# Two-layer transformer trunk: convolution, Fourier mixing, windowed attention, squared-ReLU MLPs

A Trainium2 kernel in Tile, and a series of changes to it. Each change is traced through the code, then its result is given.

The kernel keeps the activations of 1024 latent and 256 context tokens in SBUF as `xT` and handles them in the three chunks of `CHUNKS`. Weights and activations are split into a high and a low part of type `F32R`, and `mm3` adds three products per `kt` into a PSUM bank of tag `ps`, of which there are eight. Most weights arrive through `wraw` and `wsp` slots in the order of `plan`, while modulation vectors are computed by `ada_quarter` and by fillers run from `tick`. Tile derives the waits from the tiles that instructions share, and `in_order` additionally fixes the traced order on each engine for the opening loads and the opening block.

## The inputs

The reference program's inputs, by name, type and shape:

~~~text
x: float32 [1, 1024, 1024]
c: float32 [1, 1024]
ctx: float32 [1, 256, 1024]
c_ctx: float32 [1024]
ada_w: float32 [2, 1024, 6144]
ada_b: float32 [2, 6144]
norm_mix_g: float32 [2, 1024]
norm_mlp_g: float32 [2, 1024]
mlp_w1: float32 [2, 1024, 4096]
mlp_w2: float32 [2, 4096, 1024]
ab_w_in: float32 [1, 1024, 2048]
ab_conv_w: float32 [1, 3, 512]
ab_w_out: float32 [1, 1024, 1024]
na_w_qkv: float32 [1, 1024, 3072]
na_q_g: float32 [1, 64]
na_k_g: float32 [1, 64]
na_rpb: float32 [1, 16, 15, 31]
na_w_out: float32 [1, 1024, 1024]
~~~

## The kernel

This version passes the check below. Parts that the changes do not touch are left out, as marked.

~~~python
from contextlib import ExitStack, contextmanager
import concourse.bass as bass
import concourse.tile as tile
from concourse import mybir
from concourse.masks import make_identity
from concourse._compat import with_exitstack
F32 = mybir.dt.float32
F32R = mybir.dt.float32r
BF16 = mybir.dt.bfloat16
AF = mybir.ActivationFunctionType
ALU = mybir.AluOpType
AX = mybir.AxisListType
PSUM = bass.MemoryType.PSUM
DRAM = bass.MemoryType.DRAM
P = 128
D = 1024
DT = 8
NLAT = 1024
NCTX = 256
NTOK = NLAT + NCTX
EPS = 1e-6
CHUNKS = [(0, 512, 0), (512, 512, 0), (1024, 256, 1)]
BIG = -1.0e38
def rev(ap2d, hi, lo):
    if lo == 0:
        return ap2d[:, hi::-1]
    return ap2d[:, hi:lo - 1:-1]
@with_exitstack
def trunk(ctx: ExitStack, tc, x_t, cx_t, vecs, cc, ada, ada_t, w_in, w_out_2, w_fold, w_32, mlp_w1, mlp_w2, w_qkv, na_w_out_2, na_w_out_4, bias_pad,
          dft_lat, dft_ctx, dft_ch, att_mask, out):
    nc = tc.nc
    PE, ACT, DVE, POOL, SP = nc.tensor, nc.scalar, nc.vector, nc.gpsimd, nc.sync
    pp = ctx.enter_context(tc.tile_pool(name="pp", bufs=1))
    wp = ctx.enter_context(tc.tile_pool(name="wp", bufs=4))
    psp = ctx.enter_context(tc.tile_pool(name="psp", bufs=8, space=PSUM))
    dr = ctx.enter_context(tc.tile_pool(name="dr", bufs=1, space=DRAM))
    @contextmanager
    def in_order():
        traced = nc.cur_bb.bb.instructions
        start = len(traced)
        yield
        last = {}
        for i in traced[start:]:
            if i.engine in last:
                tc.add_manual_dep(i, last[i.engine], mybir.DependencyInfo(mybir.DependencyClass.NoSync, mybir.DependencyReason.DATA),
                                  reason="in_order")
            last[i.engine] = i.name
    def bank():
        return psp.tile([P, 512], F32, tag="ps", name="ps")
    waiting = []
    fillers = []
    def after(n, fn):
        waiting.append([n, fn])
    def tick(fill=0):
        for w in waiting:
            w[0] -= 1
        while waiting and min(w[0] for w in waiting) <= 0:
            k = min(range(len(waiting)), key=lambda a: waiting[a][0])
            waiting.pop(k)[1]()
        for _ in range(fill):
            if fillers:
                fillers.pop(0)()
    def flush():
        while waiting or fillers:
            tick(1)
    ident = pp.tile([P, P], F32, name="ident")
    make_identity(nc, ident)
    ones = pp.tile([P, P], F32, name="ones")
    POOL.memset(ones, 1.0)
    def warm(n):
        ps = bank()
        for _ in range(n):
            PE.matmul(ps[:, 0:P], lhsT=ones, rhs=ident, start=True, stop=True)
    def transpose(dst, src, rows=P):
        PE.transpose(dst, src, ident[:rows, :rows])
    vec = pp.tile([P, 160], F32, name="vec")
    SP.dma_start(vec, vecs)
    def ada_bias(l):
        return vec[:, 48 * l:48 * l + 48]
    def gain(which, l):
        return vec[:, 96 + 16 * which + 8 * l:96 + 16 * which + 8 * l + 8]
    def conv_tap(w, j):
        return vec[:, 144 + 4 * w + j:144 + 4 * w + j + 1]
    mods = [pp.tile([P, 48, 2], F32, name=f"mods{l}") for l in range(2)]
    gtile = [[pp.tile([P, DT, 2], F32, name=f"g{l}{k}") for k in range(2)] for l in range(2)]
    ctx5 = ExitStack()
    bp = ctx5.enter_context(tc.tile_pool(name="bigp", bufs=1))
    x_all = [(pp if i < 2 else bp).tile([P, DT, w], F32, name=f"xT{i}") for i, (_, w, _) in enumerate(CHUNKS)]
    xT = [[x_all[i][:, d, :] for i in range(3)] for d in range(DT)]
    slot, ntmp = [NTOK], [4]
    def big(name, dt=F32R):
        return bp.tile([P, slot[0]], dt, tag="big", name=name, bufs=24)
    def tmp(dt=F32):
        return bp.tile([P, 512], dt, tag="tmp", name="tmp", bufs=ntmp[0])
    def keep():
        return bp.tile([P, 512], F32, tag="ny", name="ny", bufs=3)
# ... lines 97 to 101 left out
    condT = bp.tile([P, DT, 32], F32, tag="ny", name="condT", bufs=3)
# ... lines 103 to 105 left out
    cond_d = dr.tile([2, D], F32, name="cond_d")
# ... lines 107 to 110 left out
    qk_gain = pp.tile([P, 2], F32, name="qk_gain")
# ... lines 112 to 114 left out
    def ada_issue():
        l, m, kq, dh = ada_next.pop(0)
        raw = wp.tile([P, D], F32, tag="wraw", name="raw", bufs=3)
        SP.dma_start(raw, ada_t[l, m, kq, dh])
        ada_raw.append((l, m, kq, dh, raw))
    def ada_quarter(m, q):
        raws = []
        for k in range(2):
            raw = big("araw", F32)[:, 0:D]
            SP.dma_start(raw.rearrange("p (k n) -> p k n", k=4),
                         ada[m, 4 * k:4 * k + 4, :, 256 * q:256 * q + 256].rearrange("k p n -> p k n"))
            raws.append(raw)
        pa = bank()
        def products():
            for kt in range(DT):
                o = 256 * (kt % 4)
                PE.matmul(pa[32 * (kt % 4):32 * (kt % 4) + 32, 0:256], lhsT=condT[:, kt, :], rhs=raws[kt // 4][:, o:o + 256],
                          start=(kt < 4), stop=(kt >= 4), skip_group_check=True)
        def finish():
            sb = tmp()
            ACT.copy(sb[:, 0:256], pa[:, 0:256])
            pt = bank()
            for j in range(2):
                transpose(pt[:, j * P:j * P + P], sb[:, j * P:j * P + P])
            o = 8 * m + 2 * q
            mm = mods[0][:, o:o + 2, :]
            DVE.tensor_reduce(out=mm, in_=pt[:, 0:256].rearrange("p (j g s) -> p j s g", j=2, g=4)[:, :, 0:2, :], axis=AX.X, op=ALU.add)
            DVE.tensor_tensor(out=mm, in0=mm, in1=ada_bias(0)[:, o:o + 2].unsqueeze(2).broadcast_to([P, 2, 2]), op=ALU.add)
            if m == 1:
                make_gain(0, 0, 2 * q, 2 * q + 2)
        return products, finish
    def make_gain(l, k, d0=0, d1=DT):
        DVE.scalar_tensor_tensor(
            out=gtile[l][k][:, d0:d1, :], in0=mods[l][:, 24 * k + 8 + d0:24 * k + 8 + d1, :], scalar=1.0,
            in1=gain(k, l)[:, d0:d1].unsqueeze(2).broadcast_to([P, d1 - d0, 2]), op0=ALU.add, op1=ALU.mult)
    cond_b = bp.tile([P, 2, 256], F32, name="cond_b")
    junk = bp.tile([P, 256], BF16, name="junk")
    parts = bp.tile([P, 4, DT, 2], F32, name="parts")
    in_cond = []
    def ada_cond(kq):
        if in_cond != [kq]:
            in_cond[:] = [kq]
            SP.dma_start(cond_b, cond_d[:, kq * 256:kq * 256 + 256].unsqueeze(0).broadcast_to([P, 2, 256]))
    def ada_step():
        l, m, kq, dh, raw = ada_raw.pop(0)
# ... lines 160 to 172 left out
    def ada_order(m):
        return [(kq, dh) for kq in (range(4) if m % 2 == 0 else range(3, -1, -1)) for dh in range(2)]
    def ada_last(m):
        return ada_order(m)[-1]
    def ada_filler():
        if ada_raw:
            ada_step()
        if ada_next:
            ada_issue()
            if len(ada_raw) == 1:
                ada_cond(ada_raw[0][2])
    def split_act(dst_hi, dst_lo, src, lo_eng):
        ACT.copy(dst_hi, src)
        lo_eng.tensor_tensor(out=dst_lo, in0=src, in1=dst_hi.bitcast(F32), op=ALU.subtract)
    def pieces(src, n):
        raw = wp.tile([P, D], F32, tag="wraw", bufs=3, name="raw")
        SP.dma_start(raw[:, 0:512 * n], src)
        return parted(raw, n)
    def parted(raw, n):
        ws = []
        for i in range(n):
            w = wp.tile([P, 1024], F32R, tag="wsp", name="wsp")
            split_act(w[:, 0:512], w[:, 512:1024], raw[:, 512 * i:512 * i + 512], POOL)
            ws.append(w)
        return ws
    def folded(src):
        raw = wp.tile([P, D], F32, tag="wraw", bufs=3, name="raw")
# ... lines 200 to 206 left out
    ready = []
    def plan_dense(w, ms):
        plan.append([(w[m], 2) for m in ms])
    def plan_partial(w):
        for m in range(w.shape[0]):
            plan.append([(w[m], 1)])
    def ahead(live):
        while plan and live + sum(len(u) for u in ready) + sum(n for _, n in plan[0]) <= 4:
            ready.append([w for a in plan.pop(0) for w in pieces(*a)])
    def take():
        if not ready:
            ready.append([w for a in plan.pop(0) for w in pieces(*a)])
        u = ready.pop(0)
        ahead(len(u))
        return u
    def mm3(ps, whi, wlo, ahi, alo, first, last):
        PE.matmul(ps, lhsT=whi, rhs=ahi, start=first, stop=False)
        PE.matmul(ps, lhsT=whi, rhs=alo, start=False, stop=False)
        PE.matmul(ps, lhsT=wlo, rhs=ahi, start=False, stop=last)
    def dense(pcs, ci, ahi, alo, ks=(0, DT), ps=None):
        off, w, _ = CHUNKS[ci]
        if ps is None:
            ps = bank()
        for kt in range(*ks):
            pc = pcs[kt // 4]
            q = kt % 4
            mm3(ps[:, :w], pc[:, q * P:q * P + P], pc[:, 512 + q * P:512 + q * P + P],
                ahi[kt][:, off:off + w], alo[kt][:, off:off + w], kt == 0, kt == DT - 1)
        return ps
    def residual(ps, dt, ci, l, k):
        s = CHUNKS[ci][2]
        DVE.scalar_tensor_tensor(out=xT[dt][ci], in0=ps, scalar=mods[l][:, 24 * k + 16 + dt, s:s + 1],
                                 in1=xT[dt][ci], op0=ALU.mult, op1=ALU.add)
    def partial_groups(ahi, alo, l, k, cis, kt, done=None, lag=0):
        nm = 512 // (kt * P)
        n = nm * P
        out_ = []
        state = {}
        def run(m, ci, lo_k, hi_k):
            off, w, _ = CHUNKS[ci]
            if m % nm == 0 and ("m", m // nm) not in state:
                state["m", m // nm] = take()[0]
            pc = state["m", m // nm]
            if (m, ci) not in state:
                state[m, ci] = bank()
            ps = state[m, ci]
            for q in range(lo_k, hi_k):
                o = q * n + (m % nm) * P
                mm3(ps[:, :w], pc[:, o:o + P], pc[:, 512 + o:512 + o + P],
                    ahi[q][:, off:off + w], alo[q][:, off:off + w], q == 0, q == kt - 1)
            if hi_k == kt:
                residual(ps[:, :w], m, ci, l, k)
                if done:
                    done(m, ci)
        order = [(m, ci) for m in range(DT) for ci in cis]
        for i, (m, ci) in enumerate(order):
            if i < lag:
                out_.append(lambda m=m, ci=ci: run(m, ci, 0, kt - 1))
            else:
                if i == lag:
                    for m_, ci_ in order[:lag]:
                        out_.append(lambda m=m_, ci=ci_: run(m, ci, kt - 1, kt))
                out_.append(lambda m=m, ci=ci: run(m, ci, 0, kt))
        return out_
    def rsqrt_newton(v, y, t):
        return [lambda: ACT.activation(y, v, AF.Abs_reciprocal_sqrt),
                lambda: DVE.scalar_tensor_tensor(out=t, in0=y, scalar=-0.5, in1=y, op0=ALU.mult, op1=ALU.mult),
                lambda: DVE.tensor_tensor(out=t, in0=t, in1=v, op=ALU.mult),
                lambda: DVE.scalar_tensor_tensor(out=y, in0=t, scalar=1.5, in1=y, op0=ALU.add, op1=ALU.mult)]
    class Norm:
        def __init__(self, l, k, hi, lo, room=None):
            self.l, self.k, self.hi, self.lo = l, k, hi, lo
            self.acc, self.y = {}, {}
            self.room = room or (lambda ci, which: keep())
        def square(self, dt, ci, eng=DVE):
            w = CHUNKS[ci][1]
            if dt == 0:
                self.acc[ci] = self.room(ci, 0)
                ACT.activation(self.acc[ci][:, :w], xT[dt][ci], AF.Square)
                return
            sq = tmp()
            ACT.activation(sq[:, :w], xT[dt][ci], AF.Square)
            eng.tensor_tensor(out=self.acc[ci][:, :w], in0=self.acc[ci][:, :w], in1=sq[:, :w], op=ALU.add)
        def stat(self, ci, ps=None):
            for step in self.stat_steps(ci, ps):
                step()
        def stat_steps(self, ci, ps=None):
            w = CHUNKS[ci][1]
            if ps is None:
                ps = bank()
                PE.matmul(ps[:, :w], lhsT=ones, rhs=self.acc[ci][:, :w], start=True, stop=True)
            v, y, t = (a[:, :w] for a in (tmp(), self.room(ci, 1), tmp()))
            self.y[ci] = y
            return [lambda: DVE.tensor_scalar(out=v, in0=ps[:, :w], scalar1=1.0 / D, scalar2=EPS, op0=ALU.mult, op1=ALU.add)] + rsqrt_newton(v, y, t)
        def out(self, dt, ci, on_dve=None):
            for step in self.out_steps(dt, ci, on_dve):
                step()
        def out_steps(self, dt, ci, on_dve=None):
            off, w, s = CHUNKS[ci]
            g = gtile[self.l][self.k][:, dt, s:s + 1]
# ... lines 307 to 310 left out
            if dt % 2 == 0 if on_dve is None else on_dve:
                return (lambda: DVE.scalar_tensor_tensor(out=a, in0=x, scalar=g, in1=y, op0=ALU.mult, op1=ALU.mult),
                        lambda: ACT.activation(hs, a, AF.Identity, bias=sh),
                        lambda: DVE.scalar_tensor_tensor(out=ls, in0=a, scalar=sh, in1=hs.bitcast(F32), op0=ALU.add, op1=ALU.subtract))
            def high():
                ACT.activation(a, a, AF.Identity, bias=sh, scale=g)
                ACT.copy(hs, a)
            return (lambda: POOL.tensor_tensor(out=a, in0=x, in1=y, op=ALU.mult), high,
                    lambda: DVE.tensor_tensor(out=ls, in0=a, in1=hs.bitcast(F32), op=ALU.subtract))
        def all_out(self, ci):
            for dt in range(DT):
                self.out(dt, ci)
        def start(self, ci):
            self.stat(ci)
            self.all_out(ci)
    for j in range(1, 4):
        for g in range(3):
            plan_dense(w_in, [4 * g + j])
        if j == 2:
            plan_partial(w_out_2[0])
    for t in range(4):
        plan_dense(w_in, [12 + t])
    plan_partial(w_out_2[1])
    for _ in range(2):
        plan_partial(w_out_2[1])
    def plan_mlp(l):
        for fc in range(8):
            if fc == 0:
                plan_dense(mlp_w1[l], [0, 1])
                plan_dense(mlp_w1[l], [2])
                plan_dense(mlp_w1[l], [3])
            else:
                for f in range(4):
                    plan_dense(mlp_w1[l], [4 * fc + f])
            plan_partial(mlp_w2[l, fc])
            if fc == 7:
                plan_partial(mlp_w2[l, fc])
    plan_mlp(0)
    def load_x(ci):
        off, w, s = CHUNKS[ci]
        src = (x_t[:, off:off + w] if s == 0 else cx_t).rearrange("(a p) t -> p a t", p=P)
        for q in range(0, DT, 4):
            SP.dma_start(x_all[ci][:, q:q + 4, :], src[:, q:q + 4, :])
    h_hi = [big(f"hh{d}") for d in range(DT)]
    h_lo = [big(f"hl{d}") for d in range(DT)]
    sq = [big(f"sq{i}", F32) for i in range(2)]
    y0 = big("y", F32)
    norm = Norm(0, 0, h_hi, h_lo, lambda ci, which: y0[:, CHUNKS[ci][0]:CHUNKS[ci][0] + CHUNKS[ci][1]])
    cols, cols_do = {}, {}
    def load_ada(q):
        for m in (1, 0):
            cols[m, q] = ada_quarter(m, q)
    raw0 = []
    def load_w0(hf):
        for i in range(3 * hf, 3 * hf + 3):
            if i % 2 == 0:
                raw0.append(wp.tile([P, D], F32, tag="wraw", bufs=3, name="raw"))
            SP.dma_start(raw0[i // 2][:, 512 * (i % 2):512 * (i % 2) + 512], w_in[4 * (i % 3)][:, 512 * hf:512 * hf + 512])
    with in_order():
        load_x(0)
        load_x(1)
        load_ada(0)
        SP.dma_start(cond_d.rearrange("s (k p) -> (s k) p", p=P), rth)
        load_w0(0)
        load_ada(1)
        load_ada(2)
        load_w0(1)
        load_ada(3)
        load_x(2)
    ada_next.extend((0, m) + o for m in range(2, 6) for o in ada_order(m))
    fillers.extend([ada_filler] * 33)
    y_hi, y_lo = [], []
    axs = {}
    def evac_x(j, ci, ps):
        off, w, _ = CHUNKS[ci]
        if ci == 0:
            axs[j] = big("ax", F32)
        ACT.copy(axs[j][:, off:off + w], ps[:, :w])
    def evac_c(j, ci, ps):
        off, w, _ = CHUNKS[ci]
        ax = axs[j]
        DVE.tensor_tensor(out=ax[:, off:off + w], in0=ps[:, :w], in1=ax[:, off:off + w], op=ALU.mult)
    def conv(j, cv=None, spans=((0, NLAT), (NLAT, NCTX))):
        ax, cv = axs[j], cv or big("cv", F32)
        for o, n in spans:
            POOL.tensor_scalar(out=cv[:, o:o + n], in0=ax[:, o:o + n], scalar1=conv_tap(1, j), scalar2=0.0, op0=ALU.mult, op1=ALU.add)
            DVE.scalar_tensor_tensor(out=cv[:, o + 1:o + n], in0=ax[:, o:o + n - 1], scalar=conv_tap(0, j),
                                     in1=cv[:, o + 1:o + n], op0=ALU.mult, op1=ALU.add)
            DVE.scalar_tensor_tensor(out=cv[:, o:o + n - 1], in0=ax[:, o + 1:o + n], scalar=conv_tap(2, j),
                                     in1=cv[:, o:o + n - 1], op0=ALU.mult, op1=ALU.add)
        return cv
    def evac_b(j, ci, ps, cv, yh, yl):
        off, w, _ = CHUNKS[ci]
        cs_ = cv[:, off:off + w]
        DVE.tensor_tensor(out=cs_, in0=ps[:, :w], in1=cs_, op=ALU.mult)
        split_act(yh[:, off:off + w], yl[:, off:off + w], cs_, POOL)
    for j in range(4):
        if j == 0:
            open_ = {}
            w0 = []
            def part(ci, q, g):
                open_[ci, g] = dense(w0[g::3], ci, h_hi, h_lo, (2 * q, 2 * q + 2), open_.get((ci, g)))
                if q == 3 and g < 2:
                    (evac_x, evac_c)[g](0, ci, open_[ci, g])
            def square(ci, dt, eng=DVE):
                off, w, _ = CHUNKS[ci]
                acc = sq[dt % 2][:, off:off + w]
                if dt < 2:
                    ACT.activation(acc, xT[dt][ci], AF.Square)
                    return
                t = big("sq", F32)[:, 0:w]
                ACT.activation(t, xT[dt][ci], AF.Square)
                eng.tensor_tensor(out=acc, in0=acc, in1=t, op=ALU.add)
            def sums(ci):
                off, w, _ = CHUNKS[ci]
                ps = bank()
                for i in range(2):
                    PE.matmul(ps[:, :w], lhsT=ones, rhs=sq[i][:, off:off + w], start=(i == 0), stop=(i == 1))
                return ps
            def pair(ci, q, k0=0, k1=3):
                st = pairs.setdefault((ci, q), None) or [norm.out_steps(dt, ci) for dt in (2 * q, 2 * q + 1)]
                pairs[ci, q] = st
                for k in range(k0, k1):
                    for a in st:
                        a[k]()
            pairs = {}
            parts_ = lambda ci, q: [part(ci, q, g) for g in range(2)]
            products = lambda m, q: cols[m, q][0]()
            finish = lambda m, q: cols[m, q][1]()
            def piece(hf, g):
                i = 3 * hf + g
                w = wp.tile([P, 1024], F32R, tag="wsp", name="wsp") if i < 4 else big("w0")
                split_act(w[:, 0:512], w[:, 512:1024], raw0[i // 2][:, 512 * (i % 2):512 * (i % 2) + 512], POOL)
                w0.append(w)
            with in_order():
                for dt in range(8):
                    square(0, dt)
                warm(8)
                v0 = norm.stat_steps(0, sums(0))
                warm(12)
                for dt in range(4):
                    square(1, dt, POOL if dt % 2 else DVE)
                for k in range(5):
                    v0[k]()
                    if k != 1:
                        dt = (4, 0, 5, 6, 7)[k]
                        square(1, dt, POOL if dt % 2 else DVE)
                products(1, 0)
                warm(4)
                finish(1, 0)
                pair(0, 0, 0, 1)
                v1 = norm.stat_steps(1, sums(1))
                products(0, 0)
                v1[0]()
                v1[1]()
                finish(0, 0)
                piece(0, 0)
                v1[2]()
                pair(0, 0, 1, 2)
                v1[3]()
                piece(0, 1)
                pair(0, 0, 2, 3)
                v1[4]()
                piece(0, 2)
                part(0, 0, 0)
                products(1, 1)
                pair(1, 0)
                part(0, 0, 1)
                finish(1, 1)
                pair(0, 1, 0, 1)
                part(0, 0, 2)
                products(0, 1)
                part(1, 0, 0)
                finish(0, 1)
                pair(0, 1, 1, 3)
                part(1, 0, 1)
                pair(1, 1)
                part(1, 0, 2)
                part(0, 1, 0)
                products(1, 2)
                part(0, 1, 1)
                finish(1, 2)
                part(0, 1, 2)
                products(0, 2)
                part(1, 1, 0)
                finish(0, 2)
                pair(0, 2)
                piece(1, 0)
                part(1, 1, 1)
                pair(1, 2)
                piece(1, 1)
                piece(1, 2)
                part(1, 1, 2)
                part(0, 2, 0)
                products(1, 3)
                part(0, 2, 1)
                finish(1, 3)
                part(0, 2, 2)
                products(0, 3)
                part(1, 2, 0)
                finish(0, 3)
                pair(0, 3)
                part(1, 2, 1)
                pair(1, 3)
                for dt in range(8):
                    square(2, dt, POOL if dt % 2 else DVE)
                part(1, 2, 2)
                for g in range(3):
                    part(0, 3, g)
                v2 = norm.stat_steps(2, sums(2))
                for g in range(3):
                    part(1, 3, g)
                for step in v2:
                    step()
                for q in range(4):
                    pair(2, q)
                cv = conv(0, None, ((0, NLAT),))
                yh, yl = big("yh"), big("yl")
                for ci in range(2):
                    evac_b(0, ci, open_[ci, 2], cv, yh, yl)
                for g in range(3):
                    for q in range(4):
                        part(2, q, g)
                conv(0, cv, ((NLAT, NCTX),))
                evac_b(0, 2, open_[2, 2], cv, yh, yl)
            y_hi.append(yh)
            y_lo.append(yl)
            continue
        else:
            for ev in (evac_x, evac_c):
                pcs = take()
                for ci in range(3):
                    ps = dense(pcs, ci, h_hi, h_lo)
                    ev(j, ci, ps)
                    tick(1)
        pcs = take()
        cv = conv(j)
        yh, yl = big("yh"), big("yl")
        for ci in range(3):
            ps = dense(pcs, ci, h_hi, h_lo)
            evac_b(j, ci, ps, cv, yh, yl)
            tick(ci < 2)
        y_hi.append(yh)
        y_lo.append(yl)
# ... lines 555 to 566 left out
    tc_ = [bp.tile([P, 512], F32R, tag="ny", name="tc", bufs=3) for _ in range(2)]
# ... lines 568 to 634 left out
    def g_of(j, n, part):
        if j == 2:
            return g32[n][:, 0:24], g32[n][:, 24:48]
        o = 512 * (n % 2) + 256 * part
        g = g_t[j][n // 2]
        return g[:, o:o + 128], g[:, o + 128:o + 256]
# ... lines 641 to 647 left out
    def mixed(dst, src, col):
        hi = tmp(F32R)[r24, 0:src.shape[1]]
        ACT.copy(hi, src)
        DVE.scalar_tensor_tensor(out=dst, in0=hi.bitcast(F32), scalar=vec[r24, col:col + 1], in1=src, op0=ALU.mult, op1=ALU.add)
# ... lines 652 to 690 left out
    def row_32():
        raw = wp.tile([P, D], F32, tag="wraw", bufs=3, name="raw")
        SP.dma_start(raw[r24, :], w_32)
        for i in range(2):
            mixed(w32[r24, 512 * i:512 * i + 512], raw[r24, 512 * i:512 * i + 512], 159)
    def tables(i):
        raw = big("raw", F32)
        SP.dma_start(raw[:, 0:D], dft_lat[i])
        for k in range(2):
            t = cs[2 * i + k]
            split_act(t[:, 0:512], t[:, 512:1024], raw[:, 512 * k:512 * k + 512], POOL)
# ... lines 702 to 744 left out
    def fourier_out(m):
        wgt = wf[m]
        za, zb = bank(), bank()
        for j in range(2):
            mm3(za, *wgt[j], *f_a[0][j], j == 0, False)
        PE.matmul(za, lhsT=w32[r24, m * P:(m + 1) * P], rhs=f32l[r24, :], start=False, stop=True)
        for j in range(2):
            mm3(zb, *wgt[2 + j], *f_b[0][j], j == 0, j == 1)
        gate = mods[0][:, 16 + m, 0:1]
        x0, x1, _ = xT[m]
        x1 = rev(x1, 511, 1)
        b = tmp()
        ACT.activation(b, zb, AF.Identity, scale=gate)
        DVE.scalar_tensor_tensor(out=x1, in0=za[:, 1:512], scalar=gate, in1=x1, op0=ALU.mult, op1=ALU.add)
        POOL.tensor_tensor(out=x1, in0=x1, in1=b[:, 1:512], op=ALU.add)
        DVE.scalar_tensor_tensor(out=x0, in0=za, scalar=gate, in1=x0, op0=ALU.mult, op1=ALU.add)
        (POOL if m % 2 else DVE).tensor_tensor(out=x0, in0=x0, in1=b, op=ALU.subtract)
        norm.square(m, 1)
    for m in range(DT):
        fourier_out(m)
        if m >= 2:
            norm.out(m - 2, 2)
    norm.out(6, 2)
    norm.out(7, 2)
    def close_stream(ga, gb, first, norm, wait=0):
        for g in ga:
            g()
        todo = []
        for ci in first:
            todo.append(lambda ci=ci: norm.stat(ci))
            todo.extend(lambda ci=ci, dt=dt: norm.out(dt, ci) for dt in range(DT))
        per = -(-len(todo) // max(1, len(gb) - 1 - wait))
        for i, g in enumerate(gb):
            g()
            if i >= wait:
                for _ in range(per):
                    if todo:
                        todo.pop(0)()
        for t in todo:
            t()
    gs = partial_groups(y_hi[2:4], y_lo[2:4], 0, 0, (0,), 2, done=lambda m, ci: norm.square(m, ci, POOL if m % 2 else DVE))
    close_stream(gs[:1], gs[1:], (1,), norm)
    def mlp(l, norm, cis, late, fill, end):
        hh, hl = norm.hi, norm.lo
        nf = 8
        def up(pcs, ci, uh, ul, between=None):
            off, w, _ = CHUNKS[ci]
            ps = dense(pcs, ci, hh, hl)
            if between:
                between()
            r, q = tmp(), tmp()
            ACT.activation(r[:, :w], ps[:, :w], AF.Relu)
            hs = uh[:, off:off + w]
            ACT.activation(hs, r[:, :w], AF.Square)
            POOL.tensor_tensor(out=q[:, :w], in0=r[:, :w], in1=r[:, :w], op=ALU.mult)
            DVE.tensor_tensor(out=ul[:, off:off + w], in0=q[:, :w], in1=hs.bitcast(F32), op=ALU.subtract)
        order = [ci for ci in cis if ci != late] + [late]
        for fc in range(nf):
            uh = [big("uh") for _ in range(4)]
            ul = [big("ul") for _ in range(4)]
            f = 0
            if fc == 0:
                pcs = take()
                for n, ci in enumerate(order):
                    for i in range(2):
                        w = pcs[2 * i:2 * i + 2]
                        if (n, i) == (1 - l, 0):
                            up(w, ci, uh[i], ul[i], lambda: norm.stat(late))
                            norm.all_out(late)
                        else:
                            up(w, ci, uh[i], ul[i])
                f = 2
            while f < 4:
                pcs = take()
                for ci in order:
                    up(pcs, ci, uh[f], ul[f])
                    tick(fill and ci < 2)
                f += 1
            if fc < nf - 1:
                for g in partial_groups(uh, ul, l, 1, order, 4):
                    g()
                    tick()
            else:
                flush()
                end(uh, ul)
# ... lines 830 to 832 left out
    def end0(uh, ul):
        a_hi.extend(big(f"ah{d}") for d in range(DT))
        a_lo.extend(big(f"al{d}") for d in range(DT))
        close_stream(partial_groups(uh, ul, 0, 1, (0, 2), 4, done=norm1.square),
                     partial_groups(uh, ul, 0, 1, (1,), 4, done=norm1.square), (0,), norm1, wait=0)
    ada_next.extend((1, m) + o for m in range(6) for o in ada_order(m))
    fillers.extend([ada_filler] * 49)
    mlp(0, norm, (2, 1, 0), 0, 1, end0)
    q_d = dr.tile([8, 2, P, NLAT], F32R, name="q_d")
    k_d = dr.tile([8, 2, P, NTOK], F32R, name="k_d")
    v_d = dr.tile([NTOK, D], F32, name="v_d")
    def load_qkv(u, kind, kts):
        ws = []
        for kt in kts:
            if kt % 2 == 0:
                raw2 = wp.tile([P, D], F32, tag="wraw", bufs=3, name="raw")
                SP.dma_start(raw2.rearrange("p (a b) -> p a b", a=2), w_qkv[kind, u, kt:kt + 2].rearrange("a p n -> p a n"))
            raw = raw2[:, 512 * (kt % 2):512 * (kt % 2) + 512]
            wt = wp.tile([P, 1024], F32R, tag="wsp", name="wsp") if kt < 4 else big("wq")
# ... lines 852 to 854 left out
    def raw_tile(n, dt=F32):
        return wp.tile([P, D], dt, tag="wraw", bufs=3, name="raw")[:, 0:n]
    def load_bias(tb, h):
        base = bias_pad[h:h + 1, 0:1]
        SP.dma_start(tb.rearrange("p a b -> p (a b)"), bass.AP(tensor=base.tensor, offset=base.offset, ap=[[31, 16], [1, 8], [1, 16 * 31]]))
    def bias(bm, tb, mask, o):
        n, b0 = {0: (3, 0), 384: (2, 8), 640: (2, 0)}[o]
        sl = slice(o, o + n * P)
        four = lambda v: v[:, sl].rearrange("p (c a w) -> p c a w", a=16, w=8)
        POOL.tensor_tensor(out=four(bm), in0=tb[:, :, b0:b0 + 8 * n].rearrange("p a (c w) -> p c a w", w=8),
                           in1=four(mask), op=ALU.add)
    def query_blocks(qs, qn_):
        ACT.copy(qs.rearrange("p (c i j) -> p i c j", c=8, i=16)[:, ::-1, :, ::-1],
                 qn_.rearrange("p (i c j) -> p i c j", i=16, c=8))
    def first_head():
        qn_, bm, tb = raw_tile(NLAT), raw_tile(896), raw_tile(16 * 31).rearrange("p (a b) -> p a b", b=31)
        SP.dma_start(qn_, q_d[0, :, 0:64, :].bitcast(F32))
        SP.dma_start(bm, att_mask)
        load_bias(tb, 0)
        for o in (384, 0, 640):
            bias(bm, tb, bm, o)
        qs = raw_tile(NLAT, F32R)
        query_blocks(qs, qn_)
        return qs, bm
    outs = lambda ci, d0, d1: [lambda d=d: norm1.out(d, ci) for d in range(d0, d1)]
    later = {0: [lambda: norm1.stat(2)], 1: outs(2, 0, 4) + [lambda: norm1.stat(1)], 2: outs(2, 4, 8), 3: outs(1, 0, 3), 4: outs(1, 3, 6), 5: outs(1, 6, 8)}
    units = [(u, kind) for u in range(2) for kind in (1, 0, 2)]
    ws = load_qkv(*units[0], range(8))
    for n, (u, kind) in enumerate(units):
        tiles = [0, 1, 2, 3] + ([] if kind == 0 else [8, 9]) + [4, 5, 6, 7]
        nxt = []
        for i, tt in enumerate(tiles):
            ps = bank()
            for kt in range(DT):
                ah = a_hi[kt][:, tt * P:(tt + 1) * P]
                al = a_lo[kt][:, tt * P:(tt + 1) * P]
                wh, wl = ws[kt][:, 0:512], ws[kt][:, 512:1024]
                PE.matmul(ps, lhsT=ah, rhs=wh, start=(kt == 0), stop=False)
                PE.matmul(ps, lhsT=ah, rhs=wl, start=False, stop=False)
                PE.matmul(ps, lhsT=al, rhs=wh, start=False, stop=(kt == DT - 1))
            if n == 0:
                for f in later.get(i, ()):
                    f()
            tick()
            if n + 1 == len(units) and i == 0:
                head0 = first_head()
            if n + 1 == len(units) and i == 3:
                ACT.activation(bp.tile([P, 24], F32, tag="sm", name="sm", bufs=2)[:, 0:1], ones[:, 0:1], AF.Exp)
            if n + 1 < len(units):
                if i == len(tiles) - 4:
                    nxt = load_qkv(*units[n + 1], range(4, 8))
                if i == len(tiles) - 1:
                    nxt = load_qkv(*units[n + 1], range(0, 4)) + nxt
            if kind == 2:
                vt = tmp()
                ACT.copy(vt, ps)
                (ACT if n + 1 == len(units) else SP).dma_start(v_d[tt * P:(tt + 1) * P, u * 512:u * 512 + 512], vt)
                continue
            sq = tmp()
            ACT.activation(sq, ps, AF.Square)
            sm = bp.tile([P, 24], F32, tag="sm", name="sm", bufs=2)
# ... lines 916 to 944 left out
    op_ = ctx.enter_context(tc.tile_pool(name="op", bufs=4, reuse_waits="tile"))
    ap = ctx7.enter_context(tc.tile_pool(name="atp", bufs=2, reuse_waits="tile"))
    maskt = ap.tile([P, 896], F32, name="maskt", bufs=1)
    def load_v(pr):
        vt = ap.tile([P, 10, P], F32, tag="vt", name="vt")
        win = v_d[0:NLAT, pr * P:(pr + 1) * P].rearrange("(r c w) d -> c r w d", c=8, w=8)
        for c in range(8):
            SP.dma_start(vt[:, c, :], win[c])
        SP.dma_start(vt[:, 8:10, :], v_d[NLAT:NTOK, pr * P:(pr + 1) * P].rearrange("(a p) d -> p a d", p=P))
        return vt
    def load_keys(h):
        pr, e = divmod(h, 2)
        kht = ap.tile([P, NTOK], F32R, tag="kh", name="kh", bufs=2)
        klt = ap.tile([P, NTOK], F32R, tag="kl", name="kl", bufs=2)
        for n, kk in enumerate((kht, klt)):
            SP.dma_start(kk.bitcast(F32), k_d[pr, n:n + 1, e * 64:e * 64 + 64, :].broadcast_to([2, 64, NTOK]).bitcast(F32))
        return kht, klt
    def load_tb(h):
        tb = ap.tile([P, 16, 31], F32, tag="tb", name="tb", bufs=2)
        load_bias(tb, h)
        return tb
    def load_head(h, tb=None):
        pr, e = divmod(h, 2)
        if tb is None:
            tb = load_tb(h)
        qn_ = raw_tile(NLAT)
        SP.dma_start(qn_, q_d[pr, :, e * 64:e * 64 + 64, :].bitcast(F32))
        return qn_, tb, load_keys(h)
    def queries(ld):
        qn_, tb, keys = ld
        qs = ap.tile([P, NLAT], F32R, tag="qs", name="qs", bufs=2)
        bm = ap.tile([P, 896], F32, tag="bm", name="bm", bufs=2)
        query_blocks(qs, qn_)
        return qs, *keys, bm
    def window(t):
        if t == 0:
            return 0, 2, 384
        if t == 7:
            return 6, 2, 640
        return t - 1, 3, 0
    o_hi, o_lo = [], []
    cur = {}
    def scores(h, k):
        qs, kh, kl, bm = cur[h]
        sc = bank()
        sls = []
        for e in range(2):
            t = 2 * k + e
            c0, nb, _ = window(t)
            lq = qs[:, t * P:(t + 1) * P]
            sl = bank()
            for n, kk in enumerate((kh, kl)):
                kw = kk[:, 0:NLAT].rearrange("p (r c w) -> p c r w", c=8, w=8)[:, c0:c0 + nb]
                PE.matmul(sl[:, 0:nb * P], lhsT=lq, rhs=kw, start=(n == 0), stop=(n == 1))
            for n, kk in enumerate((kh, kl)):
                PE.matmul(sc[:, e * 256:e * 256 + 256], lhsT=lq, rhs=kk[:, NLAT:NTOK], start=(n == 0), stop=(n == 1), skip_group_check=True)
            sls.append(sl)
        mx = ap.tile([P, 8], F32, tag="mx", name="mx", bufs=4)
        ps_ = []
        sbs = []
        for e in range(2):
            _, nb, bo = window(2 * k + e)
            n = nb * P
            sb = ap.tile([P, 384], F32, tag="sb", name="sb", bufs=3)
            DVE.tensor_tensor_reduce(out=sb[:, 0:n], in0=sls[e][:, 0:n], in1=bm[:, bo:bo + n], op0=ALU.add, op1=ALU.max,
                                     scale=1.0, scalar=-3.0e38, accum_out=mx[:, e:e + 1])
            sbs.append(sb)
        DVE.tensor_reduce(out=mx[:, 2:4], in_=sc.rearrange("p (a b) -> p a b", a=2), axis=AX.X, op=ALU.max)
        DVE.scalar_tensor_tensor(out=mx[:, 4:6], in0=mx[:, 0:2], scalar=0.0, in1=mx[:, 2:4], op0=ALU.add, op1=ALU.max)
        DVE.tensor_scalar(out=mx[:, 6:8], in0=mx[:, 4:6], scalar1=-1.0, scalar2=None, op0=ALU.mult)
        sums = ap.tile([P, 6], F32, tag="sums", name="sums", bufs=3)
        for e in range(2):
            n = window(2 * k + e)[1] * P
            p = ap.tile([P, 640], F32, tag="p", name="p", bufs=6)
            ACT.activation(p[:, 0:n], sbs[e][:, 0:n], AF.Exp, bias=mx[:, 6 + e:7 + e], accum_out=sums[:, e:e + 1])
            ACT.activation(p[:, n:n + 256], sc[:, e * 256:e * 256 + 256], AF.Exp, bias=mx[:, 6 + e:7 + e], accum_out=sums[:, 2 + e:3 + e])
            ps_.append(p)
        cur["p", h, k] = ps_, sums
    def scale_p(h, k):
        ps_, sums = cur["p", h, k]
        DVE.tensor_tensor(out=sums[:, 4:6], in0=sums[:, 0:2], in1=sums[:, 2:4], op=ALU.add)
        DVE.reciprocal(sums[:, 4:6], sums[:, 4:6])
        for e, eng in ((0, DVE), (1, POOL)):
            n = window(2 * k + e)[1] * P + 256
            eng.tensor_scalar(out=ps_[e][:, 0:n], in0=ps_[e][:, 0:n], scalar1=sums[:, 4 + e:5 + e], scalar2=0.0, op0=ALU.mult, op1=ALU.add)
    def turn_p(h, k):
        pts, _ = cur.pop(("p", h, k))
        pT = [ap.tile([P, 640], F32, tag="pT", name="pT", bufs=4) for _ in range(2)]
# ... lines 1033 to 1044 left out
    def values(h, k):
# ... lines 1046 to 1061 left out
        if e == 0:
            cur["o"] = [op_.tile([P, NLAT], F32R, tag=t, name=t) for t in ("oh", "ol")]
        oh, ol = cur["o"]
        rows = slice(64 * e, 64 * e + 64)
        ou = ap.tile([P, NLAT], F32, tag="ou", name="ou", bufs=2)
# ... lines 1067 to 1112 left out
    bp = ctx6.enter_context(tc.tile_pool(name="bigp2", bufs=1, reuse_waits="tile"))
# ... lines 1114 to 1117 left out
    close_stream(partial_groups(o_hi[6:], o_lo[6:], 1, 0, (0,), 2, done=norm.square, lag=3),
                 partial_groups(o_hi[4:], o_lo[4:], 1, 0, (1,), 4, done=norm.square), (0,), norm, wait=2)
    def end1(uh, ul):
        def store(m, ci):
            off, w, _ = CHUNKS[ci]
            SP.dma_start(out[m * P:(m + 1) * P, off:off + w], xT[m][ci])
        for ci in range(2):
            for g in partial_groups(uh, ul, 1, 1, (ci,), 4, done=store):
                g()
    mlp(1, norm, (0, 1), 1, 0, end1)
    ctx6.close()
_INS = ["x", "c", "ctx", "c_ctx", "ada_w", "ada_b", "norm_mix_g", "norm_mlp_g", "mlp_w1", "mlp_w2",
# ... lines 1130 to 1165 left out
def laid_out(inp):
# ... lines 1167 to 1170 left out
    parts = [cols(inp["ada_b"]), cols(inp["norm_mix_g"]), cols(inp["norm_mlp_g"]), cols(inp["c"]), cols(inp["c_ctx"]),
             cols(inp["ab_conv_w"]), np.tile(inp["na_q_g"].reshape(-1, 1), (2, 1)), np.tile(inp["na_k_g"].reshape(-1, 1), (2, 1))]
    parts = np.concatenate(parts, 1)
    vecs[:, :parts.shape[1]] = parts
    def tall(w):
        return c(w.reshape(8, P, -1, P).transpose(2, 1, 0, 3).reshape(-1, P, 8 * P))
    def flat(w, kt):
        n = 512 // kt
        return c(w.reshape(kt, P, D // n, n).transpose(2, 1, 0, 3).reshape(-1, P, 512))
# ... lines 1180 to 1210 left out
def kernel(**inputs):
# ... lines 1212 to 1218 left out
    for name, a in laid_out({n: _np.asarray(inputs[n]) for n in _INS}).items():
        arrays[f"in_{name}_dram"] = a
        args.append(nc.dram_tensor(f"in_{name}_dram", a.shape, _mybir.dt.from_np(a.dtype), kind="ExternalInput").ap())
    out = nc.dram_tensor("out_0_dram", (D, NLAT), _mybir.dt.float32, kind="ExternalOutput").ap()
# ... lines 1223 to 1227 left out
~~~

## The check

Each version is built for the chip and then run in the instruction-level simulator with its race detector on. The run must end, and the outputs must be finite and agree with the reference within bounds. A version can fail by a data race (a PSUM bank conflict among them), a semaphore race, a deadlock, NaN or inf, wrong values, a read of memory that it has not written, or a refusal by the build. The simulator fills memory that was never written with NaN and refuses most reads of bytes that still belong to an earlier tile. Tile gives a tile its slot at its first write; tiles of one tag take their slots in the order in which the code first writes them, while other ready work may be reordered; a deadlock over slots is found when the kernel is built.

## Change 1, to the kernel above

~~~diff
--- before.py
+++ after.py
@@ -323,6 +323,7 @@
         def start(self, ci):
             self.stat(ci)
             self.all_out(ci)
+    plan_dense(w_in, [8])
     for j in range(1, 4):
         for g in range(3):
             plan_dense(w_in, [4 * g + j])
@@ -360,23 +361,22 @@
     def load_ada(q):
         for m in (1, 0):
             cols[m, q] = ada_quarter(m, q)
-    raw0 = []
     def load_w0(hf):
-        for i in range(3 * hf, 3 * hf + 3):
-            if i % 2 == 0:
-                raw0.append(wp.tile([P, D], F32, tag="wraw", bufs=3, name="raw"))
-            SP.dma_start(raw0[i // 2][:, 512 * (i % 2):512 * (i % 2) + 512], w_in[4 * (i % 3)][:, 512 * hf:512 * hf + 512])
+        raw = wp.tile([P, D], F32, tag="wraw", bufs=3, name="raw")
+        for g in range(2):
+            SP.dma_start(raw[:, 512 * g:512 * g + 512], w_in[4 * g][:, 512 * hf:512 * hf + 512])
+        return raw
     with in_order():
         load_x(0)
         load_x(1)
         load_ada(0)
         SP.dma_start(cond_d.rearrange("s (k p) -> (s k) p", p=P), rth)
-        load_w0(0)
+        raw0 = [load_w0(0)]
         load_ada(1)
+        load_x(2)
         load_ada(2)
-        load_w0(1)
+        raw0.append(load_w0(1))
         load_ada(3)
-        load_x(2)
     ada_next.extend((0, m) + o for m in range(2, 6) for o in ada_order(m))
     fillers.extend([ada_filler] * 33)
     y_hi, y_lo = [], []
@@ -390,9 +390,9 @@
         off, w, _ = CHUNKS[ci]
         ax = axs[j]
         DVE.tensor_tensor(out=ax[:, off:off + w], in0=ps[:, :w], in1=ax[:, off:off + w], op=ALU.mult)
-    def conv(j, cv=None, spans=((0, NLAT), (NLAT, NCTX))):
-        ax, cv = axs[j], cv or big("cv", F32)
-        for o, n in spans:
+    def conv(j):
+        ax, cv = axs[j], big("cv", F32)
+        for o, n in ((0, NLAT), (NLAT, NCTX)):
             POOL.tensor_scalar(out=cv[:, o:o + n], in0=ax[:, o:o + n], scalar1=conv_tap(1, j), scalar2=0.0, op0=ALU.mult, op1=ALU.add)
             DVE.scalar_tensor_tensor(out=cv[:, o + 1:o + n], in0=ax[:, o:o + n - 1], scalar=conv_tap(0, j),
                                      in1=cv[:, o + 1:o + n], op0=ALU.mult, op1=ALU.add)
@@ -409,8 +409,8 @@
             open_ = {}
             w0 = []
             def part(ci, q, g):
-                open_[ci, g] = dense(w0[g::3], ci, h_hi, h_lo, (2 * q, 2 * q + 2), open_.get((ci, g)))
-                if q == 3 and g < 2:
+                open_[ci, g] = dense(w0[g::2], ci, h_hi, h_lo, (2 * q, 2 * q + 2), open_.get((ci, g)))
+                if q == 3:
                     (evac_x, evac_c)[g](0, ci, open_[ci, g])
             def square(ci, dt, eng=DVE):
                 off, w, _ = CHUNKS[ci]
@@ -438,10 +438,7 @@
             products = lambda m, q: cols[m, q][0]()
             finish = lambda m, q: cols[m, q][1]()
             def piece(hf, g):
-                i = 3 * hf + g
-                w = wp.tile([P, 1024], F32R, tag="wsp", name="wsp") if i < 4 else big("w0")
-                split_act(w[:, 0:512], w[:, 512:1024], raw0[i // 2][:, 512 * (i % 2):512 * (i % 2) + 512], POOL)
-                w0.append(w)
+                w0.extend(parted(raw0[hf][:, 512 * g:512 * g + 512], 1))
             with in_order():
                 for dt in range(8):
                     square(0, dt)
@@ -471,71 +468,55 @@
                 piece(0, 1)
                 pair(0, 0, 2, 3)
                 v1[4]()
-                piece(0, 2)
                 part(0, 0, 0)
                 products(1, 1)
                 pair(1, 0)
                 part(0, 0, 1)
                 finish(1, 1)
                 pair(0, 1, 0, 1)
-                part(0, 0, 2)
                 products(0, 1)
                 part(1, 0, 0)
                 finish(0, 1)
                 pair(0, 1, 1, 3)
                 part(1, 0, 1)
                 pair(1, 1)
-                part(1, 0, 2)
                 part(0, 1, 0)
+                for dt in range(8):
+                    square(2, dt, POOL if dt % 2 else DVE)
+                part(0, 1, 1)
                 products(1, 2)
-                part(0, 1, 1)
+                v2 = norm.stat_steps(2, sums(2))
+                part(1, 1, 0)
                 finish(1, 2)
-                part(0, 1, 2)
+                for step in v2:
+                    step()
+                pair(2, 0)
                 products(0, 2)
-                part(1, 1, 0)
+                pair(2, 1)
+                part(1, 1, 1)
                 finish(0, 2)
+                parts_(2, 0)
+                piece(1, 0)
+                piece(1, 1)
                 pair(0, 2)
-                piece(1, 0)
-                part(1, 1, 1)
+                parts_(2, 1)
+                products(1, 3)
                 pair(1, 2)
-                piece(1, 1)
-                piece(1, 2)
-                part(1, 1, 2)
                 part(0, 2, 0)
-                products(1, 3)
+                finish(1, 3)
                 part(0, 2, 1)
-                finish(1, 3)
-                part(0, 2, 2)
                 products(0, 3)
                 part(1, 2, 0)
                 finish(0, 3)
                 pair(0, 3)
                 part(1, 2, 1)
+                pair(2, 2)
+                parts_(0, 3)
                 pair(1, 3)
-                for dt in range(8):
-                    square(2, dt, POOL if dt % 2 else DVE)
-                part(1, 2, 2)
-                for g in range(3):
-                    part(0, 3, g)
-                v2 = norm.stat_steps(2, sums(2))
-                for g in range(3):
-                    part(1, 3, g)
-                for step in v2:
-                    step()
-                for q in range(4):
-                    pair(2, q)
-                cv = conv(0, None, ((0, NLAT),))
-                yh, yl = big("yh"), big("yl")
-                for ci in range(2):
-                    evac_b(0, ci, open_[ci, 2], cv, yh, yl)
-                for g in range(3):
-                    for q in range(4):
-                        part(2, q, g)
-                conv(0, cv, ((NLAT, NCTX),))
-                evac_b(0, 2, open_[2, 2], cv, yh, yl)
-            y_hi.append(yh)
-            y_lo.append(yl)
-            continue
+                parts_(2, 2)
+                pair(2, 3)
+                parts_(1, 3)
+                parts_(2, 3)
         else:
             for ev in (evac_x, evac_c):
                 pcs = take()
~~~

The change takes the third `w_in` piece of `j == 0` out of the interleaved opening, moves chunk 2's load, norm and products to earlier places, and fetches `w_in[8]` through `plan`. Two things are to be checked: whether the six `open_` banks and the `pa`, `pt` and `sums` banks fit the eight slots of `psp`, and whether each `take()` still returns the piece its caller multiplies with.

Tiles of tag `ps` take one of eight slots at their first write. Until `parts_(2, 0)` the block has four `open_` banks beside `pa`, `sums(2)` and `pt`, seven at most, and `v2` has read its bank by then. `parts_(2, 0)` raises the open banks to six, and the remaining `products` and `finish` calls use one `pa` and one `pt` at a time. `finish` traces `ACT.copy` of `pa` before `pt` is written, and the DVE reads of `pt` precede the next `products`. Six and two make eight, and every releasing reader stands earlier in the code than the claim it serves.

`w0` now has four pieces, so `w0[g::2]` yields `piece(0, g)` for `kt` 0 to 3 and `piece(1, g)` for 4 to 7. `plan_dense(w_in, [8])` heads `plan`. With `continue` gone, `j == 0` reaches `pcs = take()`, the first call of `take`, and feeds `evac_b` from `w_in[8]`. Its `ahead(2)` readies `w_in[1]`, since 2 + 2 meets the limit of 4. One unit in front is consumed by one `take()` in front, so later units keep their places.

Verdict: it passes the check.

Result: the version passed the check.

## Change 2, on top of change 1

~~~diff
--- before.py
+++ after.py
@@ -127,19 +127,19 @@
         pa = bank()
         def products():
             for kt in range(DT):
-                o = 256 * (kt % 4)
-                PE.matmul(pa[32 * (kt % 4):32 * (kt % 4) + 32, 0:256], lhsT=condT[:, kt, :], rhs=raws[kt // 4][:, o:o + 256],
-                          start=(kt < 4), stop=(kt >= 4), skip_group_check=True)
+                for j in range(2):
+                    o = 256 * (kt % 4) + j * P
+                    PE.matmul(pa[32 * j:32 * j + 32, 0:P], lhsT=condT[:, kt, :], rhs=raws[kt // 4][:, o:o + P],
+                              start=(kt == 0), stop=(kt == DT - 1), skip_group_check=True)
         def finish():
             sb = tmp()
-            ACT.copy(sb[:, 0:256], pa[:, 0:256])
+            ACT.copy(sb[0:64, 0:P], pa[0:64, 0:P])
             pt = bank()
-            for j in range(2):
-                transpose(pt[:, j * P:j * P + P], sb[:, j * P:j * P + P])
+            transpose(pt[:, 0:64], sb[0:64, 0:P], 64)
             o = 8 * m + 2 * q
-            mm = mods[0][:, o:o + 2, :]
-            DVE.tensor_reduce(out=mm, in_=pt[:, 0:256].rearrange("p (j g s) -> p j s g", j=2, g=4)[:, :, 0:2, :], axis=AX.X, op=ALU.add)
-            DVE.tensor_tensor(out=mm, in0=mm, in1=ada_bias(0)[:, o:o + 2].unsqueeze(2).broadcast_to([P, 2, 2]), op=ALU.add)
+            DVE.tensor_tensor(
+                out=mods[0][:, o:o + 2, :], in0=pt[:, 0:64].rearrange("p (j s) -> p j s", s=32)[:, :, 0:2],
+                in1=ada_bias(0)[:, o:o + 2].unsqueeze(2).broadcast_to([P, 2, 2]), op=ALU.add)
             if m == 1:
                 make_gain(0, 0, 2 * q, 2 * q + 2)
         return products, finish
~~~

The change makes `ada_quarter` accumulate each 128-column half over all eight `kt` in its own 32 partitions of `pa`, with one 64-row transpose and one add afterwards. Two things are to be checked: whether the two interleaved groups in `pa` keep their partial sums despite each other's `start=True`, and whether `pt[:, 0:64]` holds half `j`, stream `s` at column `32 * j + s`.

`condT[:, kt, :]` has 32 columns, so a matmul writes 32 partitions: `j == 0` writes 0 to 31 and `j == 1` writes 32 to 63, both in columns `0:P` of `pa`. Each half gets eight matmuls and `start` only at `kt == 0`. The Trainium skill's page on PSUM states that the clearing covers the bank only on the 32-partition quadrants being written. The `start=True` of `j == 1` therefore leaves the bits and sums of `j == 0` alone. `o = 256 * (kt % 4) + j * P` picks half `j` of the block of `kt`, so partition `32 * j + s` ends with the full sum for stream `s`.

`ACT.copy` fills `sb[0:64, 0:P]`, exactly the part that the transpose reads, and `ident[:64, :64]` matches its 64 rows. Row `32 * j + s` becomes column `32 * j + s` of `pt[:, 0:64]`. Splitting by `s=32` and keeping `0:2` gives the indices `(j, s)` of `mods[0][:, o:o + 2, :]`, and the bias is broadcast over `s`. For `m == 1`, `make_gain` follows and reads those same two columns.

Verdict: it passes the check.

Result: the version passed the check.

## Change 3, to the kernel above

~~~diff
--- before.py
+++ after.py
@@ -360,21 +360,20 @@
     def load_ada(q):
         for m in (1, 0):
             cols[m, q] = ada_quarter(m, q)
-    raw0 = []
     def load_w0(hf):
-        for i in range(3 * hf, 3 * hf + 3):
-            if i % 2 == 0:
-                raw0.append(wp.tile([P, D], F32, tag="wraw", bufs=3, name="raw"))
-            SP.dma_start(raw0[i // 2][:, 512 * (i % 2):512 * (i % 2) + 512], w_in[4 * (i % 3)][:, 512 * hf:512 * hf + 512])
+        raws = [wp.tile([P, D], F32, tag="wraw", bufs=3, name="raw") for _ in range(2)]
+        for g in range(3):
+            SP.dma_start(raws[g // 2][:, 512 * (g % 2):512 * (g % 2) + 512], w_in[4 * g][:, 512 * hf:512 * hf + 512])
+        return raws
     with in_order():
         load_x(0)
         load_x(1)
         load_ada(0)
         SP.dma_start(cond_d.rearrange("s (k p) -> (s k) p", p=P), rth)
-        load_w0(0)
+        raw0 = [load_w0(0)]
         load_ada(1)
         load_ada(2)
-        load_w0(1)
+        raw0.append(load_w0(1))
         load_ada(3)
         load_x(2)
     ada_next.extend((0, m) + o for m in range(2, 6) for o in ada_order(m))
@@ -438,9 +437,8 @@
             products = lambda m, q: cols[m, q][0]()
             finish = lambda m, q: cols[m, q][1]()
             def piece(hf, g):
-                i = 3 * hf + g
-                w = wp.tile([P, 1024], F32R, tag="wsp", name="wsp") if i < 4 else big("w0")
-                split_act(w[:, 0:512], w[:, 512:1024], raw0[i // 2][:, 512 * (i % 2):512 * (i % 2) + 512], POOL)
+                w = wp.tile([P, 1024], F32R, tag="wsp", name="wsp") if 3 * hf + g < 4 else big("w0")
+                split_act(w[:, 0:512], w[:, 512:1024], raw0[hf][g // 2][:, 512 * (g % 2):512 * (g % 2) + 512], POOL)
                 w0.append(w)
             with in_order():
                 for dt in range(8):
~~~

The change gives each call of `load_w0` two `wraw` tiles of its own, so four tiles take the place of three shared ones. Two things are to be checked: whether the fourth tile's DMA can get one of three `wraw` slots without holding back on SP a load that the releasing `piece` calls need, and whether `raw0[hf][g // 2]` names the columns that `load_w0` wrote for each `g`.

`load_w0(0)` claims two of the three `wraw` slots: its first tile is read by `piece(0, 0)` and `piece(0, 1)`, its second by `piece(0, 2)`. `load_w0(1)` puts `g` 0 and 1 into a third tile, which takes the third slot, and its DMA for `g == 2` needs a fourth. That slot comes only after `piece(0, 1)` or `piece(0, 2)` has read.

`in_order()` chains the SP DMAs in traced order, so the four `araw` DMAs of `load_ada(3)` stand behind that one. These tiles have tag `big`, and tiles of one tag are first written in code order. `sq[0]` is also `big` and is first written later in the code, by `square(0, 0)`, so it waits for `load_ada(3)`. `square(0, 0)` is the first ACT instruction of the second `in_order()` block, and the `ACT.copy` of every `piece` is chained behind it. The circle is closed: DMA, `piece`, `square(0, 0)`, `load_ada(3)`, DMA.

The indexing is right: `g // 2` and `512 * (g % 2)` agree between `load_w0` and `piece`. The fourth tile never gets a slot.

Verdict: it deadlocks.

Result: the version deadlocked.

~~~text
DeadlockException: Deadlock detected!
Tile raw_169 (needed by I-172, InstDMACopy from kernel.py::366) is waiting for a slot of tag 'wraw' of pool 'wp' (bufs=3); all of that tag's slots are held by raw_143, raw_144, raw_168.
If the tiles on a line above must be live at the same time, raise bufs= for their tag or give some of them another tag.
  line 1221, in kernel: with _tile.TileContext(nc, schedule_with_timeline_sim=True) as tc:
~~~
